# A change to a kernel

A Trainium2 kernel in Tile for eight cores. Each change is traced through the code before it is run; then its result is given, and at the end why.

## The inputs

From the reference program:

~~~python
D_MODEL = 1024
BATCH = 1
SEQ = 256
DEPTH = 2
N_META = 16
A_HEAD_DIM = 64
A_W = D_MODEL // 2
A_HEADS = A_W // A_HEAD_DIM
IDX_HEADS = 8
IDX_DIM = 64
TOPK_MAX = 256
B_HEAD_DIM = 64
B_HALF = B_HEAD_DIM // 2
B_W = D_MODEL // 4
B_HEADS = B_W // B_HEAD_DIM
C_HEAD_DIM = 64
C_W = D_MODEL // 4
C_HEADS = C_W // C_HEAD_DIM
RET_CHUNK = 128
ROPE_BASE = 10000.0
REL_BUCKETS = 32
REL_MAX_DIST = 128
D_FF = 4 * D_MODEL
Q_BLOCK = 128
EPS = 1e-6
IN_SIZES = (A_W, A_W, A_W, IDX_HEADS * IDX_DIM, IDX_DIM, IDX_HEADS, B_W, B_W, B_W, C_W, C_W, C_W, C_W)
IN_COLS = sum(IN_SIZES)
kernel_name = 'hybrid_dsa_diff_retention_block'
_first_inputs = setup_float32
_narrow_inputs = setup_float32
_drawn_inputs = setup_float32
def setup_float32(seed: int = 0) -> dict:
    key = jax.random.key(0)
    ks = jax.random.split(key, 16)
    def nrm(k, shape, scale):
        return jax.random.normal(k, shape, jnp.float32) * scale
    return {
        'x': nrm(ks[0], (BATCH, SEQ, D_MODEL), 1.0),
        'meta': nrm(ks[1], (N_META, D_MODEL), 1.0),
        'rel_bias': nrm(ks[2], (REL_BUCKETS, A_HEADS + B_HEADS), 0.5),
        'w_in': nrm(ks[3], (DEPTH, D_MODEL, IN_COLS), D_MODEL ** -0.5),
        'norm_mix': 1.0 + nrm(ks[4], (DEPTH, D_MODEL), 0.01),
        'diff_lambda': nrm(ks[5], (DEPTH, 4, B_HALF), 0.1),
        'diff_norm': 1.0 + nrm(ks[6], (DEPTH, B_HEAD_DIM), 0.01),
        'ret_norm': 1.0 + nrm(ks[7], (DEPTH, C_W), 0.01),
        'w_out': nrm(ks[8], (DEPTH, D_MODEL, D_MODEL), 0.5 * D_MODEL ** -0.5),
        'norm_ff': 1.0 + nrm(ks[9], (DEPTH, D_MODEL), 0.01),
        'w_ff1': nrm(ks[10], (DEPTH, D_MODEL, D_FF), D_MODEL ** -0.5),
        'w_ff2': nrm(ks[11], (DEPTH, D_FF, D_MODEL), 0.5 * D_FF ** -0.5),
        'final_norm': 1.0 + nrm(ks[12], (D_MODEL,), 0.01),
    }
def setup_float32(seed=0):
    import zlib
    import numpy as np
    out = dict(_first_inputs(seed))
    spreads = {}
    factors = {'norm_mix': 4.444,
     'diff_norm': 8.0,
     'ret_norm': 8.0,
     'norm_ff': 6.019,
     'final_norm': 5.776}
    for name, (base, spread) in spreads.items():
        noise = np.random.default_rng([zlib.crc32(name.encode()), seed]).standard_normal(out[name].shape)
        drawn = base * np.exp(spread * noise) if base else spread * noise
        out[name] = jnp.asarray(drawn.astype(out[name].dtype))
    for name, factor in factors.items():
        out[name] = (out[name] * factor).astype(out[name].dtype)
    return out
def setup_float32(seed=0):
    out = dict(_narrow_inputs(seed))
    wider = {'diff_norm': 11.67, 'ret_norm': 4.11, 'norm_ff': 3.48, 'final_norm': 6.5}
    for name, times in wider.items():
        mean = out[name].mean()
        out[name] = (mean + times * (out[name] - mean)).astype(out[name].dtype)
    return out
def setup_float32(seed=0):
    import zlib
    import numpy as np
    out = dict(_drawn_inputs(seed))
    spreads = {}
    factors = {}
    for name, (base, spread) in spreads.items():
        noise = np.random.default_rng([zlib.crc32(name.encode()), seed]).standard_normal(out[name].shape)
        drawn = base * np.exp(spread * noise) if base else spread * noise
        out[name] = jnp.asarray(drawn.astype(out[name].dtype))
    for name, factor in factors.items():
        out[name] = (out[name] * factor).astype(out[name].dtype)
    return out
def setup_inputs():
    return {k: jnp.asarray(v).astype(jnp.bfloat16) for k, v in setup_float32(0).items()}
~~~

## The kernel

This version passes the check below. Parts that the changes do not touch are left out, as marked.

~~~python
import math
import ml_dtypes
import numpy as np
import concourse.bass as bass
from concourse import mybir
BF = mybir.dt.bfloat16
F32 = mybir.dt.float32
AF = mybir.ActivationFunctionType
OP = mybir.AluOpType
AX = mybir.AxisListType
NPBF = ml_dtypes.bfloat16
T = 272
D = 1024
NQ = 34
NR = 32
L = 544
OFF = 271
NEG = -30000.0
BIGNEG = -1.0e30
TAKEN = -3.0e30
def input_shard_spec():
    c8 = ("core_a", "core_b", "hbm")
    return {
        "x": (None, c8, None),
        "meta": (c8, None),
        "w_ff1": (None, None, c8),
        "w_ff2": (None, c8, None),
    }
def _bucket(n):
    n = np.maximum(n, 0)
    nf = np.maximum(n, 1).astype(np.float32)
    large = 16 + (np.log(nf / np.float32(16)) / np.float32(math.log(128 / 16)) * np.float32(16)).astype(np.int32)
    large = np.minimum(large, 31)
    return np.where(n < 16, n, large)
# ... lines 35 to 75 left out
    at = 0
    def add(name, a):
        nonlocal at
        full = np.zeros((128, a.shape[1]), np.float32)
        full[:a.shape[0]] = a
        cols[name] = (at, a.shape[1])
        at += a.shape[1]
        parts.append(full)
# ... lines 84 to 136 left out
    def addf(name, a):
        nonlocal fat
        full = np.zeros((128, a.shape[1]), np.float32)
        full[:a.shape[0]] = a
        fcols[name] = (fat, a.shape[1])
        fat += a.shape[1]
        fparts.append(full)
# ... lines 144 to 167 left out
    def __init__(self, tc, eng):
        self.tc, self.eng = tc, eng
    def __getattr__(self, name):
        call = getattr(self.eng, name)
        def issue(*args, **kw):
            return self.tc.keep_in_program_order(call(*args, **kw))
        return issue
def kernel(tc, ins, outs):
# ... lines 176 to 178 left out
    pe, ve, ac, po, sp_ = (InOrder(tc, e) for e in (nc.tensor, nc.vector, nc.scalar, nc.gpsimd, nc.sync))
# ... lines 180 to 187 left out
    NC = t_core.shape[2]
# ... lines 189 to 191 left out
    with (
# ... lines 193 to 197 left out
        tc.tile_pool(name="dr", bufs=1, space=bass.MemoryType.DRAM) as dp,
    ):
        def ps(shape, dt=F32, tag="ps"):
            return pp.tile(shape, dt, name=tag, tag=tag, bufs={"ps": 4, "o": 2, "s": 2}[tag])
        def wk(name, shape, dt=F32):
            return kp.tile(shape, dt, name=name, tag=name)
        fz = cp.tile([128, 512], BF, name="fz")
        ve.memset(fz[:], 1.0)
        def fill(count, cols=512):
            t = ps([128, 512])
            for _ in range(count):
                pe.matmul(t[:, 0:cols], lhsT=fz[:, 0:128], rhs=fz[:, 0:cols], start=True, stop=True)
        ac.preload_act_table_set("natural_log_exp_and_others")
        xin = cp.tile([34, D], BF, name="xin")
        sp_.dma_start(out=xin[0:32, :], in_=ins["x"][0, :, :])
        sp_.dma_start(out=xin[32:34, :], in_=ins["meta"][:, :])
        cb = cp.tile([128, t_bf.shape[1]], BF, name="cb")
        ac.dma_start(out=cb[:, 0:256], in_=d_bf[:, 0:256])
        grow = cp.tile([48, 128], BF, name="grow")
        eps = cp.tile([128, 1], F32, name="eps")
        ve.memset(eps[:], 1e-6)
        ve.memset(grow[:], 0.0)
        grow_m = cp.tile([16, 128], BF, name="grow_m")
        ac.dma_start(out=grow_m[:], in_=ins["norm_mix"][:, :].rearrange("l (k p) -> (l k) p", p=128))
        caus = cp.tile([32, T], BF, name="caus")
        cf = cp.tile([128, t_f.shape[1]], F32, name="cf")
        t33s = cp.tile([32, 12], BF, name="t33s")
        dl = cp.tile([128, 256], BF, name="dl")
        e2 = cp.tile([8, 256], F32, name="e2")
        qsc = cp.tile([128, 2], F32, name="qsc")
        oh = cp.tile([33, L], BF, name="oh")
        po.dma_start(out=t33s[:], in_=ins["rel_bias"][:, :])
        po.dma_start(out=oh[:], in_=d_oh[:, :])
        po.dma_start(out=cf[:], in_=d_f[:, :])
        po.dma_start(out=dl[:], in_=ins["diff_lambda"][:, :, :].rearrange("a b c -> (a b c)").partition_broadcast(128))
        po.dma_start(out=grow[16:32, :], in_=ins["norm_ff"][:, :].rearrange("l (k p) -> (l k) p", p=128))
        def load_grow():
            for e in range(2):
                po.dma_start(out=grow[40:42, 64 * e:64 * e + 64], in_=ins["diff_norm"][:, :])
            po.dma_start(out=grow[42:46, :], in_=ins["ret_norm"][:, :].rearrange("l (k p) -> (l k) p", p=128))
            po.dma_start(out=grow[32:40, :], in_=ins["final_norm"][:].rearrange("(k p) -> k p", p=128))
        def load_small1():
            sp_.dma_start(out=caus[:], in_=d_caus[bass.ds(pid, 1), :, :].rearrange("o p f -> (o p) f"))
            sp_.dma_start(out=qsc[:], in_=d_qs[bass.ds(pid, 1), :, :].rearrange("o p f -> (o p) f"))
        def load_small2(g):
            ve.tensor_copy(cb[0:1, 256:257], g[:, 0, :])
            sp_.dma_start(out=cb[:, 256:], in_=d_bf[:, 256:])
        def B(name, rows=128):
            a, n = bcols[name]
            return cb[0:rows, a:a + n]
        def Fc(name, rows=128):
            a, n = fcols[name]
            return cf[0:rows, a:a + n]
        ident = B("ident")
        tcore = cp.tile([128, NC], BF, name="tcore_sb")
# ... lines 253 to 256 left out
        win = ins["w_in"]
        def chunked(t, src, K, step, gate=None):
            v = src.rearrange("(k p) c -> p k c", p=128)
            if gate is not None:
                ve.tensor_copy(t[0:1, 0:K:step, 0:1], gate.to_broadcast([1, K // step, 1]))
            for a in range(0, K, step):
                sp_.dma_start(out=t[:, a:a + step, :], in_=v[:, a:a + step, :])
        def wtile(name, cols, tag=None, K=8):
            return wp.tile([128, K, cols], BF, name=name, tag=tag or name)
        def wload(name, src, cols, step, gate=None, tag=None):
            t = wtile(name, cols, tag)
            chunked(t, src, 8, step, gate)
            return t
        def load_a(l, w, gate=None):
            t = wtile("wki%d" % l, 136)
            if gate is not None:
                ve.tensor_copy(t[0:1, 0:1, 64:65], gate)
            sp_.dma_start(out=t[:, :, 64:136], in_=win[l, :, 2048:2120].rearrange("(k p) c -> p k c", p=128))
            w["ki"] = t
        def load_k(l, w, gate=None):
            w["k"] = wload("wk%d" % l, win[l, :, bass.ds(koff, 128)], 128, 8, gate)
        def load_qi(l, w, ks, gate=None):
            if "qi" not in w:
                w["qi"] = wtile("wqi%d" % l, 512)
            v = win[l, :, 1536:2048].rearrange("(k p) c -> p k c", p=128)
            if gate is not None:
                ve.tensor_copy(w["qi"][0:1, 0:8:4, 0:1], gate.to_broadcast([1, 2, 1]))
            for a in ks:
                sp_.dma_start(out=w["qi"][:, a:a + 4, :], in_=v[:, a:a + 4, :])
        def load_q(l, w, gate=None):
            w["q"] = wload("wq%d" % l, win[l, :, bass.ds(qoff, 128)], 128, 8, gate)
        def load_core(gate):
            ve.tensor_copy(tcore[0:1, 0:1], gate[:, 0, :])
            sp_.dma_start(out=tcore[:], in_=d_core[bass.ds(pid, 1), :, :].rearrange("o p f -> (o p) f"))
        def load_v(l, w, gate=None):
            w["v"] = wload("wv%d" % l, win[l, :, bass.ds(voff, 128)], 128, 8, gate)
        def load_gc(l, w, gate=None):
            w["gc"] = wload("wgc%d" % l, win[l, :, 3656:3912], 256, 4, gate)
        def load_o(l, w, gate=None):
            w["o"] = wload("wo%d" % l, ins["w_out"][l, :, :], 1024, 1, gate, tag="wo")
        def load_f1(l, w, gate=None):
            w["f1"] = wload("wf1%d" % l, ins["w_ff1"][l, :, :], 512, 2, gate, tag="wf1")
        def load_f2(l, w, gate=None):
            t = wtile("wf2%d" % l, 1024, "wf2", 4)
            chunked(t, ins["w_ff2"][l, :, :], 4, 1, gate)
            w["f2"] = t
        W = [{}, {}]
# ... lines 304 to 307 left out
        lprod = cp.tile([128, 4, 32], F32, name="lprod")
        lsum = cp.tile([128, 4], F32, name="lsum")
        lexp = cp.tile([128, 4], F32, name="lexp")
        cvec = cp.tile([128, 2], F32, name="cvec")
        cvecm = cp.tile([48, 2], F32, name="cvecm")
        lam = cp.tile([128, 2], F32, name="lam")
        lam_init = [0.8 - 0.6 * math.exp(-0.3 * l) for l in range(2)]
        t33 = cp.tile([33, 16], BF, name="t33")
        rv_sb = cp.tile([16, L], BF, name="rv_sb")
        rv = dp.tile([16, L], BF, name="rv")
        rvt = rv[:, :]
        bias = [cp.tile([128, T], BF, name="bias%d" % t) for t in range(4)]
        biasm = cp.tile([48, T], BF, name="biasm")
        Ps = {}
        for nm_, rows_ in (("b0", 128), ("b1", 128), ("a0", 128), ("a1", 128), ("m", 48)):
            Ps[nm_] = cp.tile([rows_, 384], BF, name="P" + nm_)
            ve.memset(Ps[nm_][:, T:384], 0.0)
        qbA = cp.tile([128, 2, 384], BF, name="qbA")
        qbB = cp.tile([128, 2, 4, 32], BF, name="qbB")
        qbC = cp.tile([128, 2, 2, 32], BF, name="qbC")
        qm = cp.tile([128, 6, 48], BF, name="qm")
        qmf = qm[:].rearrange("p f c -> p (f c)")
        qmC = cp.tile([128, 2, 2, 2], BF, name="qmC")
        for t in (qbA, qbB, qbC, qm, qmC, biasm):
            ve.memset(t[:], 0.0)
        X = []
        for l in range(2):
            n = NQ if l == 0 else NR
            e = {}
            e["ki"] = xp.tile([128, 8, 2, NQ], BF, name="ki_all%d" % l)
            e["u"] = xp.tile([128, 8, NQ, 8], BF, name="u_all%d" % l)
            e["q"] = xp.tile([128, 8, n], BF, name="q_all%d" % l)
            e["K"] = xp.tile([128, 8, 384], BF, name="K_all%d" % l)
            ve.memset(e["K"][:, 6:8, T:384], 0.0)
            e["V"] = xp.tile([128, 8, 2, 128], BF, name="V_all%d" % l)
            e["Vm"] = xp.tile([128, 8, 128], BF, name="Vm_all%d" % l)
            for j in range(2):
                ac.activation(e["Vm"][:, 4 * j:4 * j + 4, :].rearrange("p f c -> p (f c)"), fz[:], AF.Copy, scale=0.0)
            for j in range(2):
                e["u2%d" % j] = xp.tile([128, 8, 4, n], BF, name="u2%d_all%d" % (j, l))
            for j in range(4):
                e["r%d" % j] = xp.tile([128, 8, 2, n], BF, name="r%d_%d" % (j, l))
            X.append(e)
        fin_all = xp.tile([128, 8, 256], BF, name="fin_all")
        shared = [t[:] for e in X for t in e.values()] + [fin_all[:]]
        gains_m = cp.tile([128, 16], F32, name="gains_m")
        gains = cp.tile([128, 48], F32, name="gains")
        Gs = [cp.tile([128, 4, NQ if l == 0 else NR], F32, name="G%d" % l) for l in range(2)]
        gd = cp.tile([128, 2], F32, name="gd")
        c80 = cp.tile([128, 1], F32, name="c80")
        ve.memset(c80[:], 80.0)
        ve.memset(t33[:], NEG)
        for l in range(2):
            ve.memset(Gs[l][:, 0:2, :], 0.0)
        h = wk("h0", [128, 8, NQ])
        fill(5)
        tp = ps([128, 8, NQ], BF)
        for k in range(8):
# ... lines 366 to 369 left out
        ve.tensor_copy(gains_m[:], gpm[:])
        fill(2)
        small = []
        def setup_gains():
            gp = ps([128, 48], BF)
            pe.transpose(gp[:], grow[:], ident[0:48, 0:48])
            ac.copy(gains[:], gp[:])
            for l in range(2):
                small.append(lambda l=l: ve.tensor_scalar(gd[:, l:l + 1], gains[:, 40 + l:41 + l], 1.0 - lam_init[l], None, OP.mult))
                small.append(lambda l=l: ve.tensor_scalar(Gs[l][:, 0:2, :], Gs[l][:, 0:2, :], gd[:, l:l + 1], None, OP.add))
        def setup_lam():
            dlv = dl[:].rearrange("p (a b c) -> p a b c", b=2, c=32)
            ve.tensor_mul(lprod[:], dlv[:, :, 0, :], dlv[:, :, 1, :])
            ve.tensor_reduce(lsum[:], lprod[:], axis=AX.X, op=OP.add)
        def setup_lam2():
            ac.activation(lexp[:], lsum[:], AF.Exp)
            small.append(lambda: ve.tensor_sub(lam[:], lexp[:, 1:4:2], lexp[:, 0:4:2]))
            for l in range(2):
                small.append(lambda l=l: ve.tensor_scalar(lam[:, l:l + 1], lam[:, l:l + 1], -lam_init[l], None, OP.add))
            for l in range(2):
                small.append(lambda l=l: ve.scalar_tensor_tensor(cvec[:, l:l + 1], Fc("cm")[:, 1:2], lam[:, l:l + 1], Fc("cm")[:, 0:1], OP.mult, OP.add))
                small.append(lambda l=l: ve.scalar_tensor_tensor(cvecm[:, l:l + 1], Fc("cmm", 48)[:, 1:2], lam[0:48, l:l + 1], Fc("cmm", 48)[:, 0:1], OP.mult, OP.add))
        def setup_rv():
            for a, n in ((0, 512), (512, 32)):
                rp = ps([16, n], tag="s")
                pe.matmul(rp[:], lhsT=t33[:], rhs=oh[:, a:a + n], start=True, stop=True)
                ac.copy(rv_sb[:, a:a + n], rp[:])
        def store_rv():
            sp_.dma_start(out=rv[:, :], in_=rv_sb[:])
        def load_bias(ts):
            for t in ts:
                src = bass.AP(tensor=rvt.tensor, offset=rvt.offset + 4 * t * L + 224 - pid * 32, ap=[[L, 4], [1, 32], [1, T]])
                sp_.dma_start(out=bias[t][:], in_=src)
        def load_biasm():
            for b in range(2):
                src = bass.AP(tensor=rvt.tensor, offset=rvt.offset + 8 * b * L + 270 - pid * 2, ap=[[L, 8], [1, 2], [1, T]])
                sp_.dma_start(out=biasm[32 * b:32 * b + 16, :], in_=src)
        def sumsq(sp, sq, k0, k1):
            for k in range(k0, k1):
                pe.matmul(sp[:], lhsT=B("ones"), rhs=sq[:, k, :], start=k == 0, stop=k == 7)
        def rstd(sp, n, power):
            ln = wk("lnv", [128, n])
            ac.activation(ln[:], sp[:], AF.Ln, bias=eps[:], scale=1.0 / D)
            r = wk("rstd", [128, n])
            ac.activation(r[:], ln[:], AF.Exp, scale=power)
            return r
        with tc.collective(replica_groups=[list(range(8))], shared_outs=shared, sems=28) as cc:
            sems = list(cc.sems)
            def gather(dst, src, pat):
                s = sems.pop(0)
                inc = cc.remote_dma_broadcast_einops(dst, src, remote_sem=s, repeat=pat)
                cc.wait_inc(s, inc, acquire=[dst])
            def a2a(dst, src, pat):
                s = sems.pop(0)
                inc = cc.remote_dma_broadcast_einops(dst, src, remote_sem=s, rearrange=pat)
                cc.wait_inc(s, inc, acquire=[dst])
            def front(l):
                n = NQ
                f = {"hg": wk("hg", [128, 8, n]), "hi": wk("hi", [128, 8, n], BF), "lo": wk("lo", [128, 8, n], BF),
                     "sq": wk("sq", [128, 8, n], BF), "sp": ps([128, n]), "kip": ps([128, n], tag="o")}
                return f
            def front_piece(l, f, h, k0, k1):
                w = W[l]
                s = slice(k0, k1)
                ac.activation(f["sq"][:, s, :], h[:, s, :], AF.Square)
                ve.tensor_mul(f["hg"][:, s, :], h[:, s, :], gains_m[:, 8 * l + k0:8 * l + k1].unsqueeze(2).to_broadcast([128, k1 - k0, NQ]))
                ve.tensor_copy(f["hi"][:, s, :], f["hg"][:, s, :])
                ve.tensor_sub(f["lo"][:, s, :], f["hg"][:, s, :], f["hi"][:, s, :])
            def front_mm(l, f, k0, k1):
                w = W[l]
                sumsq(f["sp"], f["sq"], k0, k1)
                for us in ("hi", "lo"):
                    for k in range(k0, k1):
                        pe.matmul(f["kip"][:], lhsT=w["ki"][:, k, 0:128], rhs=f[us][:, k, :],
                                  start=k == 0 and us == "hi", stop=k == 7 and us == "lo")
            def proj_wi(f, w, ks, uss=("hi", "lo")):
                if "wip" not in f:
                    f["wip"] = ps([8, NR])
                for us in uss:
                    for k in ks:
                        pe.matmul(f["wip"][:], lhsT=w["ki"][:, k, 128:136], rhs=f[us][:, k, 0:NR], start=k == 0 and us == "hi", stop=k == 7 and us == "lo")
            def proj_qi(f, w, ks, uss=("hi", "lo")):
                if "qip" not in f:
                    f["qip"] = ps([128, 4, NR], tag="o")
                for k in ks:
                    for us in uss:
                        for m in range(4):
                            pe.matmul(f["qip"][:, m, :], lhsT=w["qi"][:, k, 128 * m:128 * m + 128], rhs=f[us][:, k, 0:NR],
                                      start=k == 0 and m == 0 and us == "hi", stop=k == 7 and m == 3 and us == "lo")
            def make_wsel(wis):
                wsel = []
                for t in range(2):
                    wbp = ps([128, NR])
                    pe.matmul(wbp[:], lhsT=e2[:, 128 * t:128 * t + 128], rhs=wis[:], start=True, stop=True)
                    ws = wk("wsel%d" % t, [128, NR])
                    ve.tensor_mul(ws[:], wbp[:], Fc("delta"))
                    wsel.append(ws)
                return wsel
            def caus_bias():
                t = ps([32, T], tag="o")
                pe.matmul(t[:], lhsT=ident[0:32, 0:32], rhs=caus[:], start=True, stop=False)
                return t
            F = front(0)
            for l in range(2):
                w, x = W[l], X[l]
                n = NQ if l == 0 else NR
                metas = l == 0
                if l == 0:
                    po.tensor_copy(w["ki"][:, :, 0:64], w["ki"][:, :, 64:128])
                    load_grow()
                    front_piece(0, F, h, 0, 8)
# ... lines 481 to 489 left out
                gather(x["ki"][:].rearrange("p r a q -> p r (a q)"), khl[:].rearrange("p a q -> p (a q)"), "R p f -> S p R f")
                uht = wk("uh", [128, NQ, 8], BF)
                uh = uht[:].rearrange("p q k -> p k q")
                ve.tensor_mul(uh, F["hg"][:], r[:].unsqueeze(1).to_broadcast([128, 8, NQ]))
                gather(x["u"][:].rearrange("p r a q -> p r (a q)"), uht[:].rearrange("p a q -> p (a q)"), "R p f -> S p R f")
                g = khl[0:1, 0:1, 0:1]
                gu = uht[0:1, 0:1, 0:1]
                if l == 0:
                    load_k(0, w, gu)
                    load_small2(gu)
                else:
                    load_v(1, w, gu)
                    load_gc(1, w, gu)
                if l == 0:
# ... lines 504 to 514 left out
                    load_bias((0, 1))
                    fill(1)
                    proj_qi(F, w, range(4, 8))
                    wsel = make_wsel(wis)
                else:
                    proj_wi(F, w, range(6), ("lo",))
                    proj_wi(F, w, range(6, 8))
# ... lines 522 to 526 left out
                    proj_qi(F, w, range(6, 8))
                    fill(1)
                qip = F["qip"]
                qhi = wk("qhi", [128, 4, NR], BF)
                ac.copy(qhi[:], qip[:])
                qlo = wk("qlo", [128, 4, NR], BF)
                ve.tensor_sub(qlo[:], qip[:], qhi[:])
# ... lines 534 to 546 left out
                for t in range(2):
                    rr = wk("relu%d" % t, [128, T])
                    if t == 0:
                        ac.activation(rr[:], dpss[t][:], AF.Relu)
                    else:
                        ve.tensor_scalar(rr[:], dpss[t][:], 0.0, None, OP.max)
                    rel.append(rr)
                fill(2)
                for t in range(2):
                    pe.matmul(sps[:], lhsT=wsel[t][:], rhs=rel[t][:], start=False, stop=t == 1)
# ... lines 557 to 561 left out
                def tmax(r):
                    ve.max(top8[:, r, :], (sps if r == 0 else wrk)[:])
                    if small:
                        small.pop(0)()
                def trep(r):
                    ve.match_replace(wrk[:], top8[:, r, :], (sps if r == 0 else wrk)[:], TAKEN)
                    if small:
                        small.pop(0)()
                tmax(0)
                trep(0)
# ... lines 572 to 574 left out
                ksb = wk("ksb", [128, T], BF)
                ac.copy(ksb[:], kps[:])
                kt1 = wk("kt1", [128, T])
                po.tensor_mul(kt1[:], ksb[:], cosk)
                kpp = ps([128, T], tag="s")
                pe.matmul(kpp[:], lhsT=B("perm"), rhs=ksb[:], start=True, stop=True)
# ... lines 581 to 583 left out
                    tmax(2)
                    trep(2)
                kt2 = wk("kt2", [128, T])
                ve.tensor_mul(kt2[:], kpp[:], sink)
                kr = wk("kr", [128, T], BF)
                ve.tensor_add(kr[:], kt1[:], kt2[:])
                if l == 0:
                    load_gc(0, w, kr[0:1, 0:1].unsqueeze(1))
                qps = ps([128, 8, n], tag="s")
                for k in range(8):
                    pe.matmul(qps[:], lhsT=w["q"][:, k, :], rhs=x["u"][:, :, 0:n, k], start=k == 0, stop=k == 7)
                qsb = wk("qsb", [128, 8, n], BF)
                ac.activation(qsb[:], qps[:], AF.Copy, scale=qsc[:, 0:1])
                xq = x["q"]
                a2a(xq[:], qsb[:], "R p S f -> S p R f")
                gather(x["K"][:, :, 0:T], kr[:], "R p f -> S p R f")
                vmp = ps([16, 128])
                for k in range(8):
                    pe.matmul(vmp[:], lhsT=uf[:, 256:T, k], rhs=w["v"][:, k, :], start=k == 0, stop=k == 7)
                vms = wk("vms", [16, 128], BF)
                ac.copy(vms[:], vmp[:])
                gather(x["Vm"][0:16], vms[:], "R p f -> S p R f")
                vps = ps([128, 2, 128])
                for j in range(2):
                    for k in range(8):
                        pe.matmul(vps[:, j, :], lhsT=uf[:, 128 * j:128 * j + 128, k], rhs=w["v"][:, k, :],
                                  start=k == 0 and j == 0, stop=k == 7 and j == 1)
                vsb = wk("vsb", [128, 2, 128], BF)
                ac.copy(vsb[:], vps[:])
                gather(x["V"][:].rearrange("p r j c -> p r (j c)"), vsb[:].rearrange("p j c -> p (j c)"), "R p f -> S p R f")
                fill(3)
                for m in range(4):
                    po.tensor_copy(qbB[32 * m:32 * m + 32, :, m, :], xq[32 * m:32 * m + 32, 4:6, 0:NR])
                qcs = xq[:, 6:8, :]
                qt1 = wk("qt1", [128, 2, n])
                po.tensor_mul(qt1[:], qcs, cosq[:, 0:n].unsqueeze(1).to_broadcast([128, 2, n]))
                qpp = ps([128, 2, n])
                pe.matmul(qpp[:], lhsT=B("perm"), rhs=qcs, start=True, stop=True)
                for e in range(2):
                    a, b = 64 * e, 64 * e + 64
                    ac.copy(qbA[a:b, :, :].rearrange("p a (g y) -> p a g y", y=192)[:, :, :, 32 * e:32 * e + 32],
                            xq[a:b, 0:4, 0:NR].rearrange("p (a g) q -> p a g q", g=2))
                if metas:
                    for m in range(4):
                        ac.copy(qmf[32 * m:32 * m + 32, 176:288].rearrange("p (t y) -> p t y", y=56)[:, :, 48 + 2 * m:50 + 2 * m],
                                xq[32 * m:32 * m + 32, 4:6, NR:NQ])
                    for e in range(2):
                        a, b = 64 * e, 64 * e + 64
                        ac.copy(qmf[a:b, 0:208].rearrange("p (f y) -> p f y", y=52)[:, :, 2 * e:2 * e + 2], xq[a:b, 0:4, NR:NQ])
                K, V, Vm = x["K"], x["V"], x["Vm"]
                kts = ((0, 128, 128), (128, 256, 128), (256, 272, 16))
                def inject(dst, lhsT, src, stop=False, start=True):
                    dv = dst.rearrange("p (r q) -> p r q", q=NQ)
                    pe.matmul(dv[:, :, 0:NR], lhsT=lhsT, rhs=src[:, 16:T], start=start, stop=False)
                    pe.matmul(dv[:, :, NR:NQ], lhsT=lhsT, rhs=src[:, 0:16], start=False, stop=stop)
                def rowmax(sp_, rows, tag):
                    nm = wk("nm" + tag, [rows, 1])
                    ve.tensor_reduce(nm[:], sp_, axis=AX.X, op=OP.max, negate=True)
                    return nm
                def expo(sp_, nm, rows, tag):
                    P = Ps[tag]
                    sm = wk("sm" + tag, [rows, 1])
                    ac.activation(P[:, 0:T], sp_, AF.Exp, bias=nm[:], accum_out=sm[:])
                    return P, sm
                def recip(sm, rows, tag):
                    rs = wk("rs" + tag, [rows, 1])
                    ve.reciprocal(rs[:], sm[:])
                    return rs
                def trans(P, dg, cols):
                    tps = ps([128, 3, cols])
                    for kt, (a, b, kn) in enumerate(kts):
                        pe.matmul(tps[:, kt, :], lhsT=P[:, a:a + 128], rhs=dg, start=True, stop=True)
                    return tps
                both = ((slice(0, 128), slice(0, 2)), (slice(0, 16), slice(2, 3)))
                pta = [wk("pta%d%d" % (t, l), [128, 3, 4, n], BF) for t in range(2)]
                ptb = [wk("ptb%d%d" % (t, l), [128, 3, 2, n], BF) for t in range(2)]
                ptc = wk("ptc%d" % l, [128, 3, 4, n], BF)
                def pv(Ot, j, pt, c):
                    for kt in range(3):
                        f = pt_f[j]
                        lh = V[:, f, kt, :] if kt < 2 else Vm[:, f, :]
                        pe.matmul(Ot[:, f % 4, :], lhsT=lh, rhs=pt[:, kt, 2 * c:2 * c + 2, :].rearrange("p x q -> p (x q)"), start=kt == 0, stop=kt == 2)
                pt_f = list(range(8))
                sbs = [ps([128, T]) for _ in range(2)]
                for t in range(2):
                    inject(sbs[t][:], B("anti"), bias[2 + t])
                def rounds(a, b):
                    for r in range(a, b):
                        tmax(r)
                        trep(r)
                rounds(3 if l == 0 else 2, 5)
                tmax(5)
                qt2 = wk("qt2", [128, 2, n])
                ve.tensor_mul(qt2[:], qpp[:], sinq[:, 0:n].unsqueeze(1).to_broadcast([128, 2, n]))
                trep(5)
                for e in range(2):
                    a, b = 64 * e, 64 * e + 64
                    po.tensor_add(qbC[a:b, :, e, :], qt1[a:b, :, 0:NR], qt2[a:b, :, 0:NR])
                if metas:
                    for e in range(2):
                        a, b = 64 * e, 64 * e + 64
                        po.tensor_add(qmC[a:b, :, e, :], qt1[a:b, :, NR:NQ], qt2[a:b, :, NR:NQ])
                for t in range(2):
                    pe.matmul(sbs[t][:], lhsT=qbB[:, t, :, :].rearrange("p m q -> p (m q)"), rhs=K[:, 4 + t, 0:T], start=False, stop=True)
                if metas:
                    sm_ = ps([48, T])
                    inject(sm_[:], B("antim", 48), biasm)
                sas = [ps([128, T], tag="s") for _ in range(2)]
                for t in range(2):
                    inject(sas[t][:], B("anti"), bias[t])
                for t in range(2):
                    for g in range(2):
                        pe.matmul(sas[t][:], lhsT=qbA[:, t, 128 * g:128 * g + 128], rhs=K[:, 2 * t + g, 0:T], start=False, stop=False)
                cps = ps([128, 3, 136])
                for kt, (a, b, kn) in enumerate(kts):
                    for f in range(2):
                        pe.matmul(cps[:, kt, 64 * f:64 * f + 64], lhsT=K[:, 6 + f, a:a + 128],
                                  rhs=qbC[:, f, :, :].rearrange("p e q -> p (e q)"), start=True, stop=True)
                    if metas:
                        for f in range(2):
                            pe.matmul(cps[:, kt, 128 + 4 * f:132 + 4 * f], lhsT=K[:, 6 + f, a:a + 128],
                                      rhs=qmC[:, f, :, :].rearrange("p e q -> p (e q)"), start=True, stop=True)
                if metas:
                    for f in range(6):
                        pe.matmul(sm_[:], lhsT=qm[:, f, :], rhs=K[:, f, 0:T], start=False, stop=f == 5)
                gps = ps([128, 2, n], tag="o")
                for m in range(2):
                    for k in range(8):
                        pe.matmul(gps[:, m, :], lhsT=w["gc"][:, k, 128 * m:128 * m + 128], rhs=uh[:, k, 0:n],
                                  start=k == 0 and m == 0, stop=k == 7 and m == 1)
                fill(1 if l == 0 else 2)
                dtv = DT.rearrange("p (k x q) -> p k x q", k=3, x=4)
                dtm = DTm.rearrange("p (k x q) -> p k x q", k=3, x=4)
                def mulc():
                    ve.tensor_mul(ptc[:, :, :, 0:NR], cps[:, :, 0:128].rearrange("p k (x q) -> p k x q", x=4), dtv[:, :, :, :])
                    if metas:
                        ve.tensor_mul(ptc[:, :, :, NR:NQ], cps[:, :, 128:136].rearrange("p k (x q) -> p k x q", x=4), dtm[:, :, :, :])
                def diagb(t):
                    rs = recip(pb[t][1], 128, "b%d" % t)
                    dg = wk("dgb%d" % t, [128, 64], BF)
                    po.tensor_scalar(dg[:], B("selb"), rs[:], cvec[:, l:l + 1], OP.mult, OP.mult)
                    return dg
                def diaga(t):
                    rs = recip(pa[t][1], 128, "a%d" % t)
                    dg = wk("dga%d" % t, [128, 128], BF)
                    ve.tensor_scalar(dg[:], ident, rs[:], None, OP.mult)
                    return dg
                def copyb(t):
                    ac.copy(ptb[t][:, :, :, 0:NR], tpb[t][:].rearrange("p k (x q) -> p k x q", x=2))
                def copya(t):
                    v = tpa[t][:].rearrange("p k (x q) -> p k x q", x=4)
                    if t == 1:
                        ac.copy(pta[t][:, :, :, 0:NR], v)
                    else:
                        ve.tensor_copy(pta[t][:, :, :, 0:NR], v)
                g = vsb[0:1, 0:1, 0:1]
                load_o(l, w, g)
                load_f1(l, w, g)
                tmax(6)
                nmb = [rowmax(sbs[0][:], 128, "b0")]
                trep(6)
                nmb.append(rowmax(sbs[1][:], 128, "b1"))
                pb = [expo(sbs[t][:], nmb[t], 128, "b%d" % t) for t in range(2)]
                tmax(7)
                dgb = [diagb(0)]
                tpb = [trans(pb[0][0], dgb[0][:], 64)]
                fill(1)
                copyb(0)
                trep(7)
                dgb.append(diagb(1))
                msk = wk("msk", [32, T], BF)
                ve.tensor_scalar(msk[:], wrk[:], -2.0e30, NEG, OP.is_gt, OP.mult)
                for t in range(2):
                    inject(sas[t][:], B("dup", 32), msk, stop=True, start=False)
                if metas:
                    nmm = rowmax(sm_[:], 48, "m")
                nma = [rowmax(sas[0][:], 128, "a0")]
                nma.append(rowmax(sas[1][:], 128, "a1"))
                mulc()
                tpb.append(trans(pb[1][0], dgb[1][:], 64))
                copyb(1)
                gt = wk("gt", [128, 2, n])
                ac.activation(gt[:], gps[:], AF.Relu, bias=c80[:])
                G = Gs[l]
                for f in range(2):
                    ac.activation(G[:, 2 + f, :], gps[:, f, :], AF.Copy, scale=gains[:, 42 + 2 * l + f:43 + 2 * l + f])
                ac.activation(gt[:], gt[:], AF.Exp, scale=-1.0, bias=c80[:])
                ac.activation(gt[:], gt[:], AF.Ln, bias=1.0)
                ac.activation(gt[:], gt[:], AF.Exp, scale=-1.0)
                po.tensor_mul(G[:, 2:4, :], G[:, 2:4, :], gt[:])
                if metas:
                    Pm, smm = expo(sm_[:], nmm, 48, "m")
                pa = [expo(sas[t][:], nma[t], 128, "a%d" % t) for t in range(2)]
                OB = ps([128, 4, 2 * n], tag="o")
                OA = ps([128, 4, 2 * n], tag="o")
                dga = [diaga(0)]
                if metas:
                    rsm = recip(smm, 48, "m")
                    dgm = wk("dgm", [48, 24], BF)
                    po.tensor_scalar(dgm[:], B("selm", 48), rsm[:], cvecm[:, l:l + 1], OP.mult, OP.mult)
                dga.append(diaga(1))
                if not metas:
                    for t in range(2):
                        pv(OB, 4 + t, ptb[t], 0)
                for f in (6, 7):
                    pv(OB, f, ptc, f - 6)
                cat = wk("cat", [128, 8, n], BF)
                xsq = wk("xsq", [128, 4, n], BF)
                xg = wk("xg", [128, 4, n])
                xl = wk("xl", [128, 4, n])
                mps = ps([128, 4, n])
                def bc_out():
                    for e in range(2):
                        a, b = 64 * e, 64 * e + 64
                        ac.activation(xsq[a:b, :, :], OB[a:b, :, n * e:n * e + n], AF.Square)
                def bc_gain():
                    for e in range(2):
                        a, b = 64 * e, 64 * e + 64
                        ve.tensor_mul(xg[a:b, :, :], OB[a:b, :, n * e:n * e + n], G[a:b, :, :])
                def bc_norm():
                    pe.matmul(mps[:], lhsT=B("blk"), rhs=xsq[:], start=True, stop=True)
                    ac.activation(xl[:], mps[:], AF.Ln, bias=eps[:], scale=1.0 / 64)
                    ac.activation(xl[:], xl[:], AF.Exp, scale=-0.5)
                    bc_gain()
                def cata(t, e, eng):
                    a, b = 64 * e, 64 * e + 64
                    (eng.copy if eng is ac else eng.tensor_copy)(cat[a:b, 2 * t:2 * t + 2, :], OA[a:b, 2 * t:2 * t + 2, n * e:n * e + n])
                def pva(t):
                    for g in range(2):
                        pv(OA, 2 * t + g, pta[t], g)
                    for e in range(2):
                        cata(t, e, ve)
                tpa = [trans(pa[0][0], dga[0][:], 128)]
                copya(0)
                if metas:
                    tpm = trans(Pm, dgm[:], 24)
                    tpm4 = tpm[:].rearrange("p k (x q) -> p k x q", q=2)
                    for pt, x0, nx in ((ptb[0], 8, 2), (ptb[1], 10, 2), (pta[0], 0, 4), (pta[1], 4, 4)):
                        ac.copy(pt[:, :, :, NR:NQ], tpm4[:, :, x0:x0 + nx, :])
                else:
                    bc_out()
                tpa.append(trans(pa[1][0], dga[1][:], 128))
                copya(1)
                if metas:
                    for t in range(2):
                        pv(OB, 4 + t, ptb[t], 0)
                    bc_out()
                    pva(0)
                    bc_norm()
                else:
                    bc_norm()
                    pva(0)
                ve.tensor_mul(cat[:, 4:8, :], xg[:], xl[:])
                pva(1)
                ops = [ps([128, 4, n]) for _ in range(2)]
                def oproj(cs, j, first=False, last=False):
                    for c in cs:
                        for f in range(4):
                            o = 512 * j + 128 * f
                            pe.matmul(ops[j][:, f, :], lhsT=w["o"][:, c, o:o + 128], rhs=cat[:, c, :],
                                      start=first and c == cs[0] and f == 0, stop=last and c == cs[-1] and f == 3)
                for j in range(2):
                    oproj((0, 1) if metas else (6, 7, 4, 5), j, first=True)
                for j in range(2):
                    oproj((6, 7, 4, 5) if metas else (0, 1), j)
                for j in range(2):
                    oproj((2, 3), j, last=True)
                h2 = wk("h2", [128, 8, n])
                u2 = wk("u2", [128, 8, n], BF)
                sq2 = wk("sq2", [128, 8, n], BF)
                for j in range(2):
                    s = slice(4 * j, 4 * j + 4)
                    ve.tensor_add(h2[:, s, :], h[:, s, 0:n], ops[j][:])
                    ve.tensor_mul(u2[:, s, :], h2[:, s, :], gains[:, 16 + 8 * l + 4 * j:20 + 8 * l + 4 * j].unsqueeze(2).to_broadcast([128, 4, n]))
                    gather(x["u2%d" % j][:].rearrange("p r a q -> p r (a q)"), u2[:, s, :].rearrange("p a q -> p (a q)"), "R p f -> S p R f")
                    ac.activation(sq2[:, s, :], h2[:, s, :], AF.Square)
                sp2 = ps([128, n])
                fill(2)
                sumsq(sp2, sq2, 0, 4)
                fill(1)
                sumsq(sp2, sq2, 4, 8)
                fill(3)
                r2 = rstd(sp2, n, -1.0)
                g = u2[0:1, 4:5, 0:1]
# ... lines 868 to 871 left out
                N = 8 * n
                f1s = [ps([128, N]) for _ in range(4)]
                fs = []
                for j in range(2):
                    for m in range(4):
                        for k in range(4):
                            pe.matmul(f1s[m][:], lhsT=w["f1"][:, 4 * j + k, 128 * m:128 * m + 128], rhs=x["u2%d" % j][:, :, k, :],
                                      start=j == 0 and k == 0, stop=j == 1 and k == 3)
                for m in range(4):
                    rl = wk("rl%d" % (m % 2), [128, N])
                    fm = wk("fm%d" % m, [128, N], BF)
                    ac.activation(rl[:], f1s[m][:], AF.Relu)
                    ve.tensor_mul(fm[:], rl[:], f1s[m][:])
                    fs.append(fm)
                hn = wk("hres%d" % l, [128, 8, n])
                if l == 0:
                    po.tensor_copy(W[1]["ki"][:, :, 0:64], W[1]["ki"][:, :, 64:128])
                def ff2(p2, ft, m):
                    pe.matmul(p2[:], lhsT=w["f2"][:, m, 128 * ft:128 * ft + 128], rhs=fs[m][:], start=m == 0, stop=m == 3)
                for half in range(2):
                    p2s = [ps([128, 8, n], tag=("o", "o", "s", "s")[i] if half == 0 else "ps") for i in range(4)]
                    if half == 0:
                        for m in range(3):
                            for f in range(4):
                                ff2(p2s[f], f, m)
                    for f in range(4):
                        for m in range(3 if half == 0 else 0, 4):
                            ff2(p2s[f], 4 * half + f, m)
                    for qq in range(2):
                        q = 2 * half + qq
                        part = wk("part%d" % q, [128, 8, 2, n], BF)
                        ve.tensor_copy(part[:, :, 0, :], p2s[2 * qq][:])
                        ac.copy(part[:, :, 1, :], p2s[2 * qq + 1][:])
                        rx = x["r%d" % q]
                        a2a(rx[:].rearrange("p r a q -> p r (a q)"), part[:].rearrange("p s a q -> p s (a q)"), "R p S f -> S p R f")
                if l == 0:
                    g = part[0:1, 0:1, 0, 0:1]
                    load_k(1, W[1], g)
                    load_q(1, W[1], g)
                nxt = front(1) if l == 0 else {"hg": wk("hg", [128, 8, n]), "sq": wk("sq", [128, 8, n], BF), "sp": ps([128, n])}
                def epi(k0, k1):
                    if l == 0:
                        front_piece(1, nxt, hn, k0, k1)
                        return
                    s = slice(k0, k1)
                    ac.activation(nxt["sq"][:, s, :], hn[:, s, :], AF.Square)
                    ve.tensor_mul(nxt["hg"][:, s, :], hn[:, s, :], gains[:, 32 + k0:32 + k1].unsqueeze(2).to_broadcast([128, k1 - k0, n]))
                def epi_mm(k0, k1):
                    if l == 0:
                        front_mm(1, nxt, k0, k1)
                    else:
                        sumsq(nxt["sp"], nxt["sq"], k0, k1)
                rsc = [wk("rsc%d" % q, [128, 2, n]) for q in range(4)]
                def gat(q):
                    rps = ps([128, 2, n], tag=("o", "o", "s", "s")[q])
                    rx = x["r%d" % q]
                    for r in range(8):
                        pe.matmul(rps[:], lhsT=ident, rhs=rx[:, r, :, :], start=r == 0, stop=r == 7)
                    ve.tensor_mul(rsc[q][:], rps[:], r2[:].unsqueeze(1).to_broadcast([128, 2, n]))
                def addh(q):
                    s = slice(2 * q, 2 * q + 2)
                    ve.tensor_add(hn[:, s, :], h2[:, s, :], rsc[q][:])
# ... lines 934 to 939 left out
                epi(0, 6)
                fill(2)
                gat(3)
                addh(3)
                epi_mm(0, 6)
                if l == 0:
                    fill(1)
                epi(6, 8)
                if l == 0:
# ... lines 949 to 952 left out
                F = nxt
# ... lines 954 to 968 left out
            for j in range(4):
                (sp_ if j % 2 == 0 else ac).dma_start(
                    out=out[0, :, 256 * j:256 * j + 256].rearrange("(r p) f -> p r f", p=32), in_=fin_all[32 * j:32 * j + 32, :, :])
~~~

## The check

Each version is built for the chip and then run in the instruction-level simulator with its race detector on. The run must end, and the outputs must be finite and agree with the reference within bounds. A version can fail by a data race, a semaphore race, a deadlock, NaN or inf, wrong values, a read of memory that it has not written, or a refusal by the build. The simulator fills memory that was never written with NaN and refuses most reads of bytes that still belong to an earlier tile. Tile gives a tile its slot at its first write; tiles of one tag take their slots in the order in which the code first writes them, while other ready work may be reordered; a deadlock over slots is found when the kernel is built. The race detector takes semaphore waits and drains, with what follows from them, as order. Queue order serves between TensorE's matmuls and transposes, except in the row-tile case below; on another engine it does not order a compute instruction's write after an earlier compute instruction's read, whatever the distance. It also counts as data races, when nothing orders them, two engines on one PSUM bank and 32-partition quadrant, reads included; two matmuls from different row tiles of one tiling mode into one bank and quadrant; and two Pool instructions in which different Q7 cores both read or both write the same 16 partitions, the cores being counted from each operand's start partition. A wait on an engine's compute instruction covers its earlier compute instructions. Most reads of SBUF or PSUM bytes last written under another tensor's name are refused, padding included.

## Change 1, to the kernel above

~~~diff
--- before.py
+++ after.py
@@ -611,6 +611,32 @@
                 vsb = wk("vsb", [128, 2, 128], BF)
                 ac.copy(vsb[:], vps[:])
                 gather(x["V"][:].rearrange("p r j c -> p r (j c)"), vsb[:].rearrange("p j c -> p (j c)"), "R p f -> S p R f")
+                G = Gs[l]
+                gt = wk("gt", [128, 2, n])
+                def gc_mm():
+                    gps = ps([128, 2, n], tag="o")
+                    for m in range(2):
+                        for k in range(8):
+                            pe.matmul(gps[:, m, :], lhsT=w["gc"][:, k, 128 * m:128 * m + 128], rhs=uh[:, k, 0:n],
+                                      start=k == 0 and m == 0, stop=k == 7 and m == 1)
+                    return gps
+                def gc_clip():
+                    ve.tensor_scalar(gt[:], gps[:], -80.0, None, OP.max)
+                def gc_sig():
+                    ac.activation(gt[:], gt[:], AF.Exp, scale=-1.0)
+                    ac.activation(gt[:], gt[:], AF.Ln, bias=1.0)
+                    ac.activation(gt[:], gt[:], AF.Exp, scale=-1.0)
+                def gc_gain():
+                    for f in range(2):
+                        ve.scalar_tensor_tensor(G[:, 2 + f, :], gps[:, f, :], gains[:, 42 + 2 * l + f:43 + 2 * l + f], gt[:, f, :], OP.mult, OP.mult)
+                if not metas:
+                    gps = gc_mm()
+                    gcopy = wk("gcopy", [128, 2, n])
+                    ac.copy(gcopy[:], gps[:])
+                    gps = gcopy
+                    small.append(gc_clip)
+                    small.append(gc_sig)
+                    small.append(gc_gain)
                 fill(3)
                 for m in range(4):
                     po.tensor_copy(qbB[32 * m:32 * m + 32, :, m, :], xq[32 * m:32 * m + 32, 4:6, 0:NR])
@@ -706,11 +732,6 @@
                 if metas:
                     for f in range(6):
                         pe.matmul(sm_[:], lhsT=qm[:, f, :], rhs=K[:, f, 0:T], start=False, stop=f == 5)
-                gps = ps([128, 2, n], tag="o")
-                for m in range(2):
-                    for k in range(8):
-                        pe.matmul(gps[:, m, :], lhsT=w["gc"][:, k, 128 * m:128 * m + 128], rhs=uh[:, k, 0:n],
-                                  start=k == 0 and m == 0, stop=k == 7 and m == 1)
                 fill(1 if l == 0 else 2)
                 dtv = DT.rearrange("p (k x q) -> p k x q", k=3, x=4)
                 dtm = DTm.rearrange("p (k x q) -> p k x q", k=3, x=4)
@@ -747,7 +768,6 @@
                 tmax(7)
                 dgb = [diagb(0)]
                 tpb = [trans(pb[0][0], dgb[0][:], 64)]
-                fill(1)
                 copyb(0)
                 trep(7)
                 dgb.append(diagb(1))
@@ -761,19 +781,16 @@
                 nma.append(rowmax(sas[1][:], 128, "a1"))
                 mulc()
                 tpb.append(trans(pb[1][0], dgb[1][:], 64))
-                copyb(1)
-                gt = wk("gt", [128, 2, n])
-                ac.activation(gt[:], gps[:], AF.Relu, bias=c80[:])
-                G = Gs[l]
-                for f in range(2):
-                    ac.activation(G[:, 2 + f, :], gps[:, f, :], AF.Copy, scale=gains[:, 42 + 2 * l + f:43 + 2 * l + f])
-                ac.activation(gt[:], gt[:], AF.Exp, scale=-1.0, bias=c80[:])
-                ac.activation(gt[:], gt[:], AF.Ln, bias=1.0)
-                ac.activation(gt[:], gt[:], AF.Exp, scale=-1.0)
-                po.tensor_mul(G[:, 2:4, :], G[:, 2:4, :], gt[:])
                 if metas:
+                    gps = gc_mm()
+                    gc_clip()
                     Pm, smm = expo(sm_[:], nmm, 48, "m")
+                else:
+                    copyb(1)
                 pa = [expo(sas[t][:], nma[t], 128, "a%d" % t) for t in range(2)]
+                if metas:
+                    copyb(1)
+                    gc_sig()
                 OB = ps([128, 4, 2 * n], tag="o")
                 OA = ps([128, 4, 2 * n], tag="o")
                 dga = [diaga(0)]
@@ -829,6 +846,7 @@
                         pv(OB, 4 + t, ptb[t], 0)
                     bc_out()
                     pva(0)
+                    gc_gain()
                     bc_norm()
                 else:
                     bc_norm()
~~~

### Trace

1. The diff, hunk by hunk.
 - Hunk 1, after the `V` gather: binds `G` and `gt` earlier and defines `gc_mm`, `gc_clip`, `gc_sig` and `gc_gain`. For l = 1 it runs the gate matmuls into a tag "o" PSUM tile, copies that to the new SBUF tile `gcopy` and puts three closures on `small`.
 - Hunk 2: removes the old `gps` matmuls (tag "o") that stood before `fill(1 if l == 0 else 2)`.
 - Hunk 3: removes a `fill(1)` (tag "ps") after `trans(pb[0]...)`.
 - Hunk 4: removes the old gate chain, including the Pool `tensor_mul` into `G[:, 2:4, :]`. For l = 0 it adds `gc_mm` and `gc_clip` before the `"m"` softmax, with `copyb(1)` and `gc_sig` after `pa`. For l = 1 it keeps `copyb(1)` before `pa`.
 - Hunk 5: for l = 0, `gc_gain()` between `pva(0)` and `bc_norm()`.

2. Arithmetic of the gate. The old form is relu(x + 80), then exp(80 - that), giving exp(-max(x, -80)). The new form is max(x, -80), then Exp with scale -1: the same value. Ln with bias 1 and Exp with scale -1 follow in both. The gain was `gps * gains * gt` in two instructions and is now one `scalar_tensor_tensor` with two mults. Values agree up to rounding.

3. Operand legality. `gc_clip` reads one tensor and writes SBUF `gt`. `gc_gain` takes `gps[:, f, :]` (PSUM at l = 0, SBUF `gcopy` at l = 1), the SBUF scalar column of `gains`, and SBUF `gt`. The Trainium skill's page on PSUM allows a VectorE instruction one tensor input from PSUM, and here there is never a second. All operands start at partition 0, so no two inputs start in different quadrants. Legal.

4. Do the closures run, and on the right names? `small` receives 4 entries from `setup_gains` and 1 + 2 + 4 = 7 from `setup_lam2`, 11 in all. The lines calling these setups are left out. At l = 0 there are eight `tmax` and eight `trep`, 16 calls that may pop. At l = 1 `rounds(2, 5)` makes six calls that may pop; with an empty list beforehand, `tmax(2)` pops the clip, `trep(2)` the sigmoid chain and `tmax(3)` the gain. `gps` was rebound to `gcopy` before any of these, and `l`, `G` and `gt` have not been rebound. `bc_gain` reads `G` much later. This closes for l = 1.

5. Tag "o" at l = 1. `ps` gives "o" two slots. `sps` from `caus_bias` is read by `tmax(0)` and `trep(0)`, both ahead of the new `gc_mm`. The new tile's only reader is `ac.copy(gcopy[:], gps[:])`, which comes directly after its matmuls. So it is released early, and later `OB` and `OA` can have both slots. No cycle here.

6. Tag "o" at l = 0. Question: who holds the two slots when `OA` is first written?
 - `gps = gc_mm()` is first written before `expo(sm_[:], nmm, 48, "m")`. Its readers are `gc_clip` and, new in hunk 5, `gc_gain`.
 - `OB = ps([128, 4, 2 * n], tag="o")` is first written by `for f in (6, 7): pv(OB, f, ptc, f - 6)`. Its readers are `bc_out` and `bc_gain`; `bc_gain` is the last statement of `bc_norm`.
 - `OA = ps([128, 4, 2 * n], tag="o")` is first written in `pva(0)`, by `pv(OA, 0, pta[0], 0)`.
 - Sizes: `gps` is 2·34·4 = 272 bytes, and `OB` and `OA` are 4·68·4 = 1088 bytes. Each takes a bank slot of its own.
 The l = 0 order of statements is `pv(OB, 4..5)`, `bc_out()`, `pva(0)`, `gc_gain()`, `bc_norm()`.

7. Following the slots with numbers. Write the slots as o0 and o1. After `sps` dies, `gps` takes one, say o0. `OB` takes o1. At `pva(0)` the first matmul into `OA` wants a third tile of a two-slot tag. Could o1 be free? No: `bc_gain` reads `OB` inside `bc_norm`, after `pva(0)`. Could o0 be free? Its last reader is `gc_gain`, written after `pva(0)`.

8. Might reordering rescue it? Other ready work may move, so could `gc_gain` run before the first matmul into `OA`? `pva(t)` ends with `for e in range(2): cata(t, e, ve)`, and `cata` on `ve` is a `tensor_copy` that reads `OA`. `gc_gain` is also issued through `ve`. `ve` is an `InOrder` wrapper whose calls go through `self.tc.keep_in_program_order(...)`, so the two `cata` copies precede `gc_gain` on VectorE. The chain is:
 - the matmul into `OA` waits for a slot, so for the release of `gps` or of `OB`;
 - the release of `gps` waits for `gc_gain`;
 - `gc_gain` follows `cata(0, 0, ve)` and `cata(0, 1, ve)` in VectorE's order;
 - those copies need the data that the `OA` matmuls write.
 That is a closed cycle. The other exit, `OB`, closes on itself too: `bc_gain` is a VectorE instruction behind `gc_gain`, and the `mps` matmul in `bc_norm` stands behind the `OA` matmuls on TensorE.

9. Comparison with the code before. There the old `gps` had its last reads, the Relu and two Copy activations, ahead of any `OB` write, so only `OB` and `OA` were live together. Each takes one of the two slots, and the order was satisfiable. The l = 1 branch keeps that property by copying out to `gcopy`; the l = 0 branch reads PSUM directly and late.

10. Remaining places. The tag "ps" at l = 0 has four slots: `sbs` 0 and 1, `sm_` and `cps`. `sbs` are freed by the `pb` expos before `tpb` needs a slot, and `cps` by `mulc`. Delaying `copyb(1)` past `pa` holds `tpb[1]` longer, but `copyb(1)` is queued on ScalarE before the first `copya`-side reads and needs nothing from `tpa`, so no cycle arises there. `gcopy` adds 2·32·4 = 256 bytes per partition. Dropping one `fill` removes only scratch matmuls. The removed Pool multiply took with it only its own waits; `G` is now written by VectorE and read by VectorE, with order left to Tile.

11. Weighing. Arithmetic, operands and closures hold. The l = 0 ordering of `pva(0)` ahead of `gc_gain` needs three live tiles in the two "o" slots. The cycle is fixed by slot count and VectorE program order, so no schedule avoids it. The forecast is a deadlock over slots, found when the kernel is built.

Verdict before the run: it deadlocks (chance of passing: 3 in 100).

### Result

The version deadlocked.

~~~text
concourse.bass_interp.DeadlockException: Deadlock detected!
Tile o_720 (needed by I-770, InstMatmult from kernel.py::173) is waiting for a slot of tag 'o' (without tag= or offset=, a tile's tag is its name) of pool 'ps' (bufs=2); all of that tag's slots are held by o_691, o_719.
If the tiles on a line above must be live at the same time, raise bufs= for their tag or give some of them another tag.
Core 0, ins I-771, InstMatmult from kernel.py::173 deadlocked waiting for instruction I-770, InstMatmult from kernel.py::173 to start in instruction I-771
Core 0, ins I-772, InstMatmult from kernel.py::173 deadlocked waiting for instruction I-771, InstMatmult from kernel.py::173 to start in instruction I-772
Core 0, ins I-777, InstTensorCopy from kernel.py::173 deadlocked waiting for instruction I-772, InstMatmult from concourse/ker
~~~

## Trying a fix

Steps 6 to 8 found it: o_720 is `OA`, held out by o_691 (`gps`) and o_719 (`OB`). I-770 is its first matmul. The message is cut at I-777, likely a `cata` copy. `gc_gain` must precede `pva(0)` to free `gps`; `OB` must stay for `bc_gain`.

~~~diff
--- before.py
+++ after.py
@@ -846,6 +846,6 @@
                         pv(OB, 4 + t, ptb[t], 0)
                     bc_out()
+                    gc_gain()
                     pva(0)
-                    gc_gain()
                     bc_norm()
                 else:
~~~

Ahead of `pva(0)`, `gc_gain` needs only `gps`, `gains` and the `gt` that `gc_sig` leaves, none of which waits for `OA`. Its two reads end the life of `gps`, so `OA` takes that slot while `OB` keeps the other. The order of writes to `G` before `bc_gain` is unchanged. The remaining risk is a fault that the deadlock hid, such as the late `copyb(1)` or the l = 1 closures; traced by hand, both close. Chance of passing: 88 in 100.

The patched version passed the check.

The run confirms that with `gc_gain()` ahead of `pva(0)` the two slots of tag "o" suffice, and that no second fault lay behind the deadlock; the patched version was not run on a chip. The patch cures the fault: the first `OA` matmul now waits for `gc_sig` and `gc_gain`, and neither waits for `OA`. The "must" in the text before the patch is too strong. By the code, copying `gps` to SBUF at l = 0, as the l = 1 branch does, would also free the slot with `gc_gain` left where it was.

## Why change 1 failed

The rule, two slots for tag "o" plus program order on `ve`, comes from the code and the message: a tile that waits for a slot cannot be written if every tile that holds one still has a use that waits, through data or through an engine's order, for an access of the waiting tile. Before the change, the Relu and the two Copy reads of `gps` stood in the code ahead of every write of `OB` and behind no access of `OA`, so `gps` could be released before `OA` was first written.

On a chip. The build stops while the instructions are being ordered, so no program exists and nothing reaches a chip.

The trace in hindsight. The forecast was right. Step 8 decided it, and steps 6 and 7 supply the count of three live tiles for two slots. Step 2 miscounts the gain: its "two instructions" and "one" are lines of code. The old gain was three instructions, two Copy activations and one multiply, and the new one is two `scalar_tensor_tensor` instructions. Recounted: 2·34·4 = 272, 4·68·4 = 1088, 2·32·4 = 256 bytes, and six calls in `rounds(2, 5)` that may pop, of which three find a closure if the list was empty before. Step 4 rests partly on left-out lines: the round-1 calls and the places where `setup_gains` and `setup_lam2` are called. The failing run does not settle the arithmetic, operand or l = 1 steps; the patched version keeps those lines, the PSUM operand of `gc_clip` and `gc_gain` at l = 0 included, and it passed, so the check accepts them.

To carry over. When a change moves the last read of a PSUM tile later, count the tiles of its tag that are live at the next first write, and check whether each of them has a use left that waits, through data or an engine's order, for an access of the tile that wants the slot.
